# A change to a kernel

A Trainium2 kernel in Tile. Each change is traced through the code before it is run; then its result is given, and at the end why.

## The inputs

From the reference program:

~~~python
D_MODEL = 1024
BATCH = 1
SEQ = 256
DEPTH = 2
D_FF = 2816
DEEPNORM_ALPHA = (2.0 * DEPTH) ** 0.25
DEEPNORM_BETA = (8.0 * DEPTH) ** -0.25
LN_EPS = 1e-5
RMS_EPS = 1e-6
CONV_K = 4
GDN_QK_HEADS = 4
GDN_V_HEADS = 8
GDN_DK = 128
GDN_DV = 128
GDN_CHUNK = 64
GDN_QK_W = GDN_QK_HEADS * GDN_DK
GDN_V_W = GDN_V_HEADS * GDN_DV
GDN_CONV_DIM = 2 * GDN_QK_W + GDN_V_W
SSD_D_INNER = D_MODEL
SSD_HEADDIM = 64
SSD_HEADS = SSD_D_INNER // SSD_HEADDIM
SSD_GROUPS = 2
SSD_STATE = 128
SSD_CHUNK = 128
SSD_CONV_DIM = SSD_D_INNER + 2 * SSD_GROUPS * SSD_STATE
HYB_IN = GDN_CONV_DIM + GDN_V_W + 2 * GDN_V_HEADS + SSD_D_INNER + SSD_CONV_DIM + SSD_HEADS
HYB_OUT = GDN_V_W + SSD_D_INNER
NSA_HEADS = 16
NSA_GROUPS = 2
NSA_DK = 64
NSA_DV = 64
ROPE_DIM = NSA_DK // 4
ROPE_THETA = 500000.0
CMP_LEN = 32
CMP_STRIDE = 16
CMP_HIDDEN = 256
SEL_LEN = 64
SEL_TOPK = 8
SEL_LOCAL = 2
FORCE_SCORE = 1e4
WINDOW = 512
Q_BLOCK = 128
kernel_name = 'hybrid_gdn_ssd_nsa_macaron_deepnorm'
~~~

The reference program's inputs, by name, type and shape:

~~~text
x: float32 [1, 256, 1024]
positions: int32 [1, 256]
ln_g: float32 [2, 3, 1024]
ln_b: float32 [2, 3, 1024]
ffn_w_in: float32 [2, 2, 1024, 5632]
ffn_w_out: float32 [2, 2, 2816, 1024]
hyb_w_in: float32 [1, 1024, 5664]
gdn_conv_w: float32 [1, 4, 2048]
gdn_a_log: float32 [1, 8]
gdn_dt_bias: float32 [1, 8]
gdn_norm_w: float32 [1, 128]
ssd_conv_w: float32 [1, 4, 1536]
ssd_conv_b: float32 [1, 1536]
ssd_a_log: float32 [1, 16]
ssd_dt_bias: float32 [1, 16]
ssd_d: float32 [1, 16]
ssd_norm_w: float32 [1, 1024]
hyb_w_out: float32 [1, 2048, 1024]
nsa_w_in: float32 [1, 1024, 1840]
nsa_cmp_pos: float32 [1, 2, 32, 64]
nsa_cmp_w1: float32 [1, 2, 2048, 256]
nsa_cmp_w2: float32 [1, 2, 256, 64]
nsa_w_out: float32 [1, 1024, 1024]
~~~

## The kernel

This version passes the check below. Parts that the changes do not touch are left out, as marked.

~~~python
import math
from contextlib import ExitStack
import numpy as np
import concourse.bass as bass
import concourse.tile as tile
from concourse import mybir
F32 = mybir.dt.float32
F32R = mybir.dt.float32r
I32 = mybir.dt.int32
AF = mybir.ActivationFunctionType
OP = mybir.AluOpType
AX = mybir.AxisListType.X
AX2 = mybir.AxisListType.XY
PSUM = bass.MemoryType.PSUM
P = 128
T = 256
D = 1024
KD = D // P
DFF = 2816
ALPHA = (2.0 * 2) ** 0.25
LN_EPS = 1e-5
RAW, M4 = 4, 36
CAPS = {
    "raw": (RAW, "SB"), "m4": (M4, "SB"), "x": (2, "SB"),
    "cv": (3, "SB"),
    "ps": (2, bass.MemoryType.PSUM), "mp": (2, bass.MemoryType.PSUM), "acc": (4, bass.MemoryType.PSUM),
}
QUOTAS = {"M": None, "S": (8, 8), "Z": (4, 4), "L": (4, 4), "G": (4, 4), "P": (5, 5), "Q": (5, 5), "W": (12, 24)}
KEPT = ("L", "G")
SHARE = {"tensor": 1.0}
NSA_SB = (("acc",), ("acc", "ps"), ("ps",), ("ps",))
FIRST_BASE, FIRST_STEP, FIRST_X = 36, (2, 2), 1024
CATCH = 1
W_HYB, W_NSA = (60.0, 140.0, 25.0, 40.0, 15.0), (70.0, 60.0, 40.0, 20.0)
KEEP_WARM = 5500
def H3(t, h):
    return t.rearrange("p (h t) -> p h t", h=h)
DEBUG = None
TRACE = None
class Tl:
    def __init__(self, tag, shape, dtype, name, stream, quota, space):
        self.tag, self.shape, self.dtype, self.name = tag, list(shape), dtype, name
        self.stream, self.quota, self.space = stream, quota, space
        self.real = None
        self.acc = []
        self.left = 0
        self.end = 0.0
        self.order = None
        self.slot_free = None
    def view(self):
        n = 1
        for s in self.shape[1:]:
            n *= s
        return V(self, (), 0, self.shape[0], np.arange(n, dtype=np.int32).reshape(self.shape[1:]), self.dtype)
class V:
    def __init__(self, t, chain, p0, p1, ids, dtype):
        self.t, self.chain, self.p0, self.p1, self.ids, self.dtype = t, chain, p0, p1, ids, dtype
    @property
    def shape(self):
        return [self.p1 - self.p0] + list(self.ids.shape)
    def _new(self, step, ids, p0=None, p1=None, dtype=None):
        return V(self.t, self.chain + (step,), self.p0 if p0 is None else p0, self.p1 if p1 is None else p1, ids,
                 dtype or self.dtype)
    def __getitem__(self, key):
        k = key if isinstance(key, tuple) else (key,)
        a, b, st = k[0].indices(self.p1 - self.p0)
        assert st == 1
        return self._new(("get", key), self.ids[k[1:]], self.p0 + a, self.p0 + b)
    def rearrange(self, pat, **sizes):
        def toks(s):
            out, cur = [], None
            for w in s.replace("(", " ( ").replace(")", " ) ").split():
                if w == "(":
                    cur = []
                elif w == ")":
                    out.append(cur)
                    cur = None
                elif cur is None:
                    out.append([w])
                else:
                    cur.append(w)
            return out
        left, right = (toks(s) for s in pat.split("->"))
        assert left[0] == right[0] and len(left[0]) == 1
        dims = {}
        for grp, n in zip(left[1:], self.ids.shape, strict=True):
            known = 1
            free = None
            for w in grp:
                if w in sizes:
                    dims[w] = sizes[w]
                    known *= sizes[w]
                else:
                    assert free is None
                    free = w
            if free is not None:
                dims[free] = n // known
        names = [w for g in left[1:] for w in g]
        x = self.ids.reshape([dims[w] for w in names])
        x = x.transpose([names.index(w) for g in right[1:] for w in g])
        shape = []
        for g in right[1:]:
            n = 1
            for w in g:
                n *= dims[w]
            shape.append(n)
        return self._new(("re", pat, sizes), x.reshape(shape))
    def to_broadcast(self, shape):
        return self._new(("bc", list(shape)), np.broadcast_to(self.ids, shape[1:]))
    def bitcast(self, dt):
        return self._new(("bit", dt), self.ids, dtype=dt)
    def real(self):
        x = self.t.real
        for s in self.chain:
            if s[0] == "get":
                x = x[s[1]]
            elif s[0] == "re":
                x = x.rearrange(s[1], **s[2])
            elif s[0] == "bc":
                x = x.to_broadcast(s[1])
            else:
                x = x.bitcast(s[1])
        return x
class Op:
    __slots__ = ("eng", "fn", "args", "kw", "idx", "prio", "cost", "table", "deps", "succ", "ndep", "ready", "start",
                 "end", "alloc", "dense", "alts", "tiles", "nbytes", "quad", "port")
class Plan:
    SEM = 150.0
    LAT = {"tensor": dict(tensor=0.0, vector=197.0, scalar=197.0, gpsimd=224.0, sync=250.0),
           "vector": dict(tensor=202.0, vector=127.0, scalar=165.0, gpsimd=155.0, sync=120.0),
           "scalar": dict(tensor=217.0, vector=152.0, scalar=131.0, gpsimd=170.0, sync=150.0),
           "gpsimd": dict(tensor=203.0, vector=100.0, scalar=150.0, gpsimd=112.0, sync=150.0)}
    LATE = 84.0
    SWITCH = 1300.0
    def __init__(self):
        self.ops = []
        self.tiles = []
        self.base = 0
        self.gate = None
        for e in ("tensor", "vector", "scalar", "gpsimd", "sync"):
            setattr(self, e, _Eng(self, e))
    def tile(self, tag, shape, dtype, name, stream="", quota=None, space="SB"):
        t = Tl(tag, shape, dtype, name, stream, quota, space)
        self.tiles.append(t)
        return t.view()
    def add(self, eng, fn, args, kw, alts=None):
        op = Op()
        op.eng, op.fn, op.args, op.kw, op.idx = eng, fn, args, kw, len(self.ops)
# ... lines 149 to 194 left out
    def price(self, op, eng, fn, args, kw):
        def n(a):
            return a.ids.size
        ps = lambda a: isinstance(a, V) and a.t.space == bass.MemoryType.PSUM
        if eng == "tensor":
# ... lines 200 to 202 left out
            N, M = r.ids.size, l.ids.size
# ... lines 204 to 212 left out
        N = n(args[0]) if isinstance(args[0], V) else n(args[1])
        if isinstance(args[1] if len(args) > 1 else None, V):
            N = max(N, n(args[1]))
# ... lines 216 to 239 left out
    def latency(self, op, eng, to):
        late = eng == "tensor" and not op.quad and op.args[1].dtype != F32R and op.args[2].ids.size <= P
        return self.LAT[eng][to] + (self.LATE if late and to != "tensor" else 0.0)
    @staticmethod
    def quadrant(op):
        l, r = op.args[1:3]
        return l.p1 - l.p0 <= 64 or (op.fn != "transpose" and l.dtype != F32R and l.ids.size <= 64)
    @staticmethod
    def port(eng, fn, args):
        if eng == "gpsimd":
            return fn in ("tensor_tensor", "tensor_copy") and args[-1] is not OP.pow
        if eng != "vector":
            return False
        sb = [isinstance(a, V) and a.t.space == "SB" for a in args]
        if fn == "tensor_tensor":
            return sb[1] and sb[2]
        if fn == "scalar_tensor_tensor":
            return sb[1] and sb[3]
        return fn in ("tensor_copy", "tensor_scalar") and sb[0] and sb[1]
    TURN = 150.0
    TABLES = {"Exp": "exp", "Silu": "silu", "Sin": "silu"}
    def order(self, caps):
# ... lines 262 to 290 left out
        recent = []
        order = []
        left = len(ops)
        def pending_before(tag, stream, idx):
            for k, q in queues.items():
                if k[0] == tag and k[1] != stream and k[1] not in KEPT and heads[k] < len(q) and q[heads[k]].order < idx:
                    return True
            return False
        def release_ready(op):
            for e in [op.eng] + [a[0] for a in (op.alts or [])]:
                ready[e].append(op)
        def try_alloc(key):
            q = queues[key]
            while heads[key] < len(q):
                t = q[heads[key]]
                wait = blocked[key].get(id(t))
                if not wait:
                    return
                fs = free_slots[t.tag]
                if not fs:
                    return
                if t.quota is not None:
                    small, big = t.quota
                    lim = small if pending_before(t.tag, t.stream, t.order) else big
                    if live[key] >= lim:
                        return
                i = min(range(len(fs)), key=lambda j: fs[j])
                t.slot_free = fs.pop(i)
                live[key] += 1
                heads[key] += 1
                del blocked[key][id(t)]
                granted.append(t)
                for op in wait:
# ... lines 324 to 327 left out
        def try_tag(tag):
            n = -1
            while n != len(granted):
                n = len(granted)
                for k in queues:
                    if k[0] == tag:
                        try_alloc(k)
        def deps_done(op):
            for t in list(op.alloc or []):
                if t.slot_free is not None:
                    op.alloc.remove(t)
                    op.ready = max(op.ready, t.slot_free)
            if op.alloc:
                for t in op.alloc:
                    blocked[(t.tag, t.stream)].setdefault(id(t), []).append(op)
                for tag in {t.tag for t in op.alloc}:
                    try_tag(tag)
            else:
                release_ready(op)
# ... lines 347 to 430 left out
    def emit(self, tc, pools, order):
        nc = tc.nc
        count = 0
        with tc.manual_schedule():
            for eng, fn, args, kw in order:
                def res(a):
                    nonlocal count
                    if not isinstance(a, V):
                        return a
                    t = a.t
                    if t.real is None:
                        pool, bufs = pools[t.tag]
                        count += 1
                        t.real = pool.tile(t.shape, t.dtype, name=f"{t.name}_{count}", tag=t.tag)
                    return a.real()
                r = getattr(getattr(nc, eng), fn)(*[res(a) for a in args], **{k: res(a) for k, a in kw.items()})
                if DEBUG is not None:
                    DEBUG(r, eng, fn, args)
class _Eng:
    def __init__(self, plan, name):
        self._plan, self._name = plan, name
    def __getattr__(self, fn):
        return lambda *args, **kw: self._plan.add(self._name, fn, args, kw)
class _Gate:
    def __init__(self, plan, idx):
        self.plan, self.idx = plan, idx
    def __enter__(self):
        self.plan.gate = self.idx
    def __exit__(self, *a):
        self.plan.gate = None
class K:
    NT = 2
    LAG = 5
    def __init__(self, plan, ins, caps):
        self.nc = self.plan = plan
        self.i = ins
        self.caps = caps
        self.consts()
    def one(self, shape, name, dtype=F32, bufs=1):
        tag = "c_" + name
        self.caps.setdefault(tag, (bufs, "SB"))
        return self.plan.tile(tag, shape, dtype, name, stream="")
    def sm(self, shape, name, bufs=1, dtype=F32):
        n = 1
        for s in shape[1:]:
            n *= s
        if self.arena is None or self.arena[1] + n > 1024:
            self.arena = [self.m4(1024, "arena"), 0]
        t, o = self.arena
        self.arena[1] += n
        v = t[:shape[0], o:o + n]
        if dtype != F32:
            v = v.bitcast(dtype)
        if len(shape) > 2:
            names = "abcdef"[:len(shape) - 1]
            v = v.rearrange(f"p ({' '.join(names)}) -> p {' '.join(names)}", **dict(zip(names, shape[1:])))
        return v
    def m4(self, n, name, stream="M", dtype=F32):
        quota = QUOTAS[stream]
        return self.plan.tile("m4", [P, 1024], dtype, name, stream=stream, quota=quota)[:, :n]
    def pair(self, name):
        t = self.plan.tile("cv", [P, 2 * T], F32, name)
        return t[:, :T], t[:, T:]
    def bank(self, tag):
        return self.plan.tile(tag, [P, 512], F32, tag, space=bass.MemoryType.PSUM)
    def consts(self):
        nc = self.nc
        self.ones = self.one([P, P], "ones")
        nc.gpsimd.memset(self.ones, 1.0)
        def sel(name, op, cm, cj):
            m = self.one([P, P], name)
            nc.gpsimd.affine_select(m, self.ones, pattern=[[cj, P]], compare_op=op, fill=0.0, base=0,
                                    channel_multiplier=cm)
            return m
        self.zeros = self.one([P, P], "zeros")
        nc.gpsimd.memset(self.zeros, 0.0)
        self.ident = sel("ident", OP.is_equal, 1, -1)
        self.m_le = sel("m_le", OP.is_ge, -1, 1)
        self.m_lt = sel("m_lt", OP.is_gt, -1, 1)
        self.m_gt = sel("m_gt", OP.is_gt, 1, -1)
        self.m_gtr = self.one([P, P], "m_gtr", F32R)
        self.copy(self.m_gtr, self.m_gt)
        self.mhalf = self.one([P, 1], "mhalf")
        nc.vector.memset(self.mhalf, -0.5)
    def copy(self, out, in_):
        self.plan.add("scalar", "activation", (out, in_, AF.Copy), {}, alts=[("vector", "tensor_copy", (out, in_), {})])
    def zero(self, t):
        n = int(t.ids.size) // P
        if len(t.shape) == 3:
            t = t.rearrange("p a b -> p (a b)")
        self.nc.sync.dma_start(H3(t, n), self.zeros[:, None, :].to_broadcast([P, n, P]))
    def split(self, hi, lo, src):
        self.copy(hi, src)
        self.nc.vector.tensor_tensor(lo, src, hi.bitcast(F32), OP.subtract)
    def unit(self, srcs, parts):
        raw = self.plan.tile("raw", [P, 2048], F32, "raw", stream="W")
        for dst, src in srcs:
            self.nc.sync.dma_start(dst(raw), src)
        out = []
        for f in parts:
            v = f(raw)
            n = int(v.ids.size)
            shape = v.shape
            hi = self.m4(n, "whi", "W", F32R)
            lo = self.m4(n, "wlo", "W", F32R)
            if len(shape) == 3:
                hi, lo = (t.rearrange("p (a b) -> p a b", a=shape[1]) for t in (hi, lo))
            self.split(hi, lo, v)
            out.append((hi, lo))
        return out
    def unit_cols(self, w, c0, n):
        v3 = lambda r: r[:, :KD * n].rearrange("p (k n) -> p k n", k=KD)
        parts = [lambda r, e=e: v3(r)[:, :, e * P:(e + 1) * P] for e in range(n // P)]
        return self.unit([(v3, w[:, :, c0:c0 + n])], parts)
    def unit_rows(self, w, k0, nk, c0, n):
        v3 = lambda r: r[:, :nk * n].rearrange("p (k n) -> p k n", k=nk)
        g = min(nk, 1024 // n)
        out = self.unit([(v3, w[:, k0:k0 + nk, c0:c0 + n])],
                        [lambda r, e=e: v3(r)[:, e:e + g, :] for e in range(0, nk, g)])
        return [(hi[:, k, :], lo[:, k, :]) for hi, lo in out for k in range(g)]
    def tok_weights(self, w, c0, n):
        nk = 2048 // n
        out = []
        for k0 in range(0, KD, nk):
            out += self.unit_rows(w, k0, min(nk, KD), c0, n)
        return out
    def pair_weights(self, w, c0, c1, n):
        out = []
        for k0 in range(0, KD, 4):
            raw = self.plan.tile("raw", [P, 2048], F32, "raw", stream="W")
# ... lines 561 to 573 left out
    def mm3(self, out, a, b, start, stop):
        (ah, al), (bh, bl) = a, b
        mm = self.nc.tensor.matmul
        mm(out, ah, bh, start=start, stop=False)
        mm(out, ah, bl, start=False, stop=False)
        mm(out, al, bh, start=False, stop=stop)
    def new_x(self, name="x"):
        t = self.plan.tile("x", [P, KD, 2, 2, P], F32R, "x", stream="")
        return [t[:, :, 0], t[:, :, 1], t]
    def transpose_half(self, x, b, h, q, scale=None, c0=None):
        nc = self.nc
        c0 = q * 512 if c0 is None else c0
# ... lines 586 to 596 left out
    def xk(self, x, k):
        return tuple(x[e][:, k].rearrange("p b t -> p (b t)") for e in range(2))
    def xb(self, x, b, k):
        return x[0][:, k, b, :], x[1][:, k, b, :]
    def proj_two(self, x, w):
        ps = self.bank("ps")
        mm = self.nc.tensor.matmul
        for k in range(KD):
            mm(ps, w[0][:, k, :], x[2][:, k].rearrange("p h b t -> p (h b t)"), start=k == 0, stop=False)
        for k in range(KD):
            mm(ps[:, :T], w[1][:, k, :], self.xk(x, k)[0], start=False, stop=k == KD - 1)
        return ps
    def add_two(self, out, ps):
        self.nc.scalar.activation(out, ps[:, T:], AF.Copy)
        self.nc.vector.tensor_tensor(out, ps[:, :T], out, OP.add)
    def proj_steps(self, x, w, ps):
        for k in range(KD):
            self.mm3(ps, (w[0][:, k, :], w[1][:, k, :]), self.xk(x, k), k == 0, k == KD - 1)
            yield
# ... lines 616 to 636 left out
    def proj_tok(self, x, b, w, ps):
        for _ in self.proj_tok_steps(x, b, w, ps):
            pass
    def proj_tok_steps(self, x, b, w, ps):
        mm = self.nc.tensor.matmul
        for k in range(KD):
            xh, xl = self.xb(x, b, k)
            mm(ps, xh, w[k][0], start=k == 0, stop=False)
            mm(ps, xl, w[k][0], start=False, stop=False)
            yield
        for k in range(KD):
            mm(ps, self.xb(x, b, k)[0], w[k][1], start=False, stop=k == KD - 1)
            if k % 2:
                yield
    def late(self):
        return _Gate(self.plan, self.mark)
    def ln_params(self, l, j):
        g = self.m4(D, "lng", "W")
        bb = self.m4(D, "lnb", "W")
        for t, n in ((g, 'ln_g'), (bb, 'ln_b')):
            self.nc.sync.dma_start(t, self.i[n][l, j:j + 1, :].partition_broadcast(P).rearrange("p a d -> p (a d)"))
        return g, bb
    def layer_norm(self, b, acc, s, gb, x, last):
        nc, V = self.nc, self.nc.vector
# ... lines 661 to 680 left out
    def scale_h(self, b):
        for c in range(2):
            s = slice(c * 512, (c + 1) * 512)
            self.nc.scalar.activation(self.ah[b][:, s], self.ah[b][:, s], AF.Copy, scale=ALPHA)
    def out_terms(self, acc, terms, first, last, then):
        n = len(terms)
        def go(b, f, c):
            st, w = terms[f]
            cs = slice(c * 512, (c + 1) * 512)
            self.mm3(acc[b][c], st(b), (w[0][:, cs], w[1][:, cs]), first and f == 0, last and f == n - 1)
# ... lines 691 to 701 left out
    def accs(self):
        return [[self.bank("acc") for c in range(2)] for b in range(2)]
    def ffn(self, l, j, x, then):
# ... lines 705 to 707 left out
        acc = self.accs()
        NF = DFF // P
        NT = 1 if self.first else self.NT
        pairs = {}
        def gtiles(f):
            if f // 2 not in pairs:
                pairs[f // 2] = self.m4(1024, "g", "G", F32R).rearrange("p (a t) -> p a t", a=4)
            v = pairs[f // 2]
            return v[:, f % 2 * 2, :], v[:, f % 2 * 2 + 1, :]
        def out_mm(b, f, g, wo, cols=range(2)):
            for c in cols:
                cs = slice(c * 512, (c + 1) * 512)
                bs = slice(b * P, (b + 1) * P)
                self.mm3(acc[b][c], (g[0][:, bs], g[1][:, bs]), (wo[0][:, cs], wo[1][:, cs]), f == 0, f == NF - 1)
# ... lines 722 to 759 left out
        def flush(keep):
            while len(todo) > keep:
                f, g, wo = todo.pop(0)
                out_mm(0, f, g, wo)
                if f >= NF - self.LAG:
                    late.append((f, g, wo))
                else:
                    out_mm(1, f, g, wo)
# ... lines 768 to 800 left out
    def row(self, n, name, srcs):
        t = self.sm([P, n], name)
        o = 0
        for s in srcs:
            m = s.shape[-1]
            with self.late():
                self.nc.sync.dma_start(t[:, o:o + m], s.partition_broadcast(P).rearrange("p a d -> p (a d)"))
            o += m
        return t
    def level_masks(self):
        nc = self.nc
        lm = self.sm([P, 2, 32], "lm")
        for lev in (4, 5):
            n = 1 << lev
            nb = 32 // n
            for c in range(2):
                v = lm[c * 64:(c + 1) * 64, lev - 4, :].rearrange("p (j i) -> p j i", i=n)
                o = self.ones[c * 64:(c + 1) * 64, :32].rearrange("p (j i) -> p j i", i=n)
                nc.gpsimd.affine_select(v, o, pattern=[[-2 * n, nb], [0, n]], compare_op=OP.is_ge, fill=0.0,
                                        base=-n, channel_multiplier=1)
                nc.gpsimd.affine_select(v, v, pattern=[[2 * n, nb], [0, n]], compare_op=OP.is_ge, fill=0.0,
                                        base=2 * n - 1, channel_multiplier=-1)
        hm = self.sm([P, 2], "hm")
        nc.vector.tensor_reduce(hm, self.ident.rearrange("p (q a c) -> p a q c", a=2, c=16), AX2, OP.add)
        return lm, hm
    def conv_tile(self, ps, cw, off, n, c, bias, dst):
        nc = self.nc
        w = lambda k: cw[:, off + k * n + c:off + k * n + c + 1]
        cv, src = self.pair("cv")
        nc.scalar.activation(src, ps, AF.Copy)
        if bias is None:
            nc.scalar.activation(cv, src, AF.Copy, scale=w(3))
        else:
            nc.scalar.activation(cv, src, AF.Identity, scale=w(3), bias=bias)
        for d in (1, 2, 3):
            nc.vector.scalar_tensor_tensor(cv[:, d:], src[:, :T - d], w(3 - d), cv[:, d:], OP.mult, OP.add)
        nc.scalar.activation(dst, cv, AF.Silu)
    def sigmoid(self, dst, src):
        V = self.nc.vector
        V.tensor_scalar(dst, src, -1.0, 87.0, OP.mult, OP.min)
        self.nc.scalar.activation(dst, dst, AF.Exp)
        V.tensor_scalar(dst, dst, 1.0, None, OP.add)
        V.reciprocal(dst, dst)
    def decays(self, g, dst, stream, bank):
        nc = self.nc
        for q in range(2):
            bm = self.m4(1024, "bm", stream, F32R).rearrange("p (e h t) -> p e h t", e=2, h=4)
            for e in range(2):
                nc.gpsimd.affine_select(bm[:, e], g[e][:, q * 4:q * 4 + 4, None].to_broadcast([P, 4, P]),
                                        pattern=[[0, 4], [1, P]], compare_op=OP.is_ge, fill=0.0, base=0,
                                        channel_multiplier=-1)
            ps = self.bank(bank)
            for e in range(2):
                nc.tensor.matmul(ps, self.m_gtr, bm[:, e].rearrange("p h t -> p (h t)"), start=e == 0, stop=e == 1)
            nc.scalar.activation(dst[:, q * 4:q * 4 + 4, :], H3(ps, 4), AF.Exp)
    def z_gate(self, x, w_in, c0, zs):
        ws = [self.tok_weights(w_in, c0 + c * 512, 512) for c in range(2)]
        for b in range(2):
            for c in range(2):
                ps = self.bank("ps")
                self.proj_tok(x, b, ws[c], ps)
                self.nc.scalar.activation(zs[b][:, c * 512:(c + 1) * 512], ps, AF.Silu)
    def z_gate_steps(self, x, w_in, c0, zs, gated):
        for c in range(2):
            w = self.tok_weights(w_in, c0 + c * 512, 512)
            for b in range(2):
                ps = self.bank("ps")
                for k in range(KD):
                    self.mm3(ps, self.xb(x, b, k), w[k], k == 0, k == KD - 1)
                    yield
                z = zs[b][:, c * 512:(c + 1) * 512]
                self.nc.scalar.activation(z, ps, AF.Copy)
                self.nc.scalar.activation(z, z, AF.Silu)
            gated.append(c)
    def hybrid(self, x, then):
        self.arena = None
        nc, i = self.nc, self.i
        V = nc.vector
# ... lines 879 to 881 left out
        two = lambda t: t.rearrange("p (h r) -> p h r", r=2)
# ... lines 883 to 906 left out
        ps = self.bank("ps")[:32, :T]
# ... lines 908 to 914 left out
        sm = self.sm([P, 2, 32], "smg")
        self.copy(sm, H3(pt[:, :64], 2))
        nc.scalar.activation(rate, rate, AF.Exp)
        beta = self.sm([P, 2, 8], "beta")
        self.sigmoid(beta, sm[:, :, 0:8])
# ... lines 920 to 924 left out
        V.scalar_tensor_tensor(t1, xs, -1.0, xs, OP.mult, OP.max)
        nc.scalar.activation(t1, t1, AF.Exp, scale=-1.0)
        V.tensor_scalar(t2, t1, 2.0, None, OP.add)
        V.reciprocal(t2, t2)
        V.tensor_tensor(t1, t1, t2, OP.mult)
        V.tensor_tensor(t2, t1, t1, OP.mult)
        V.tensor_scalar(sp, t2, 2.0 / 19, 2.0 / 17, OP.mult, OP.add)
        for n in (15, 13, 11, 9, 7, 5, 3, 1):
            V.tensor_tensor(sp, sp, t2, OP.mult)
            V.tensor_scalar(sp, sp, 2.0 / n, None, OP.add)
        V.tensor_tensor(sp, sp, t1, OP.mult)
        V.scalar_tensor_tensor(sp, xs, 0.0, sp, OP.max, OP.add)
        g = self.sm([P, 2, 24], "g24")
        V.scalar_tensor_tensor(g, sp, -1.0, rate[:, None, :].to_broadcast([P, 2, 24]), OP.mult, OP.mult)
        gh, gl = (self.sm([P, 2, 24], n, dtype=F32R) for n in ("gh", "gl"))
        V.tensor_copy(gh, g)
        V.tensor_tensor(gl, g, gh.bitcast(F32), OP.subtract)
        g2 = [gh, gl]
        pg = self.bank("mp")
        gf = g.rearrange("p b h -> p (b h)")
        for n, m in enumerate((self.m_le, self.m_gt, self.ones)):
            nc.tensor.matmul(pg[:, n * 48:(n + 1) * 48], m, gf, start=True, stop=True)
        E = self.sm([P, 3, 2, 24], "E")
        nc.scalar.activation(E.rearrange("p a b h -> p (a b h)"), pg[:, :144], AF.Exp)
        eg, ek = E[:, 0], E[:, 1]
        kT = H3(self.m4(1024, "kT"), 4)
        qT = H3(self.m4(1024, "qT"), 4)
        def gdn_conv(dests, banks=("ps", "ps")):
            for n in range(0, len(dests), 2):
                w = self.unit_cols(w_in, dests[n][0] * P, 256)
                for e in range(2):
                    c, dst = dests[n + e]
                    ps = self.bank(banks[e])[:, :T]
                    yield from self.proj_steps(x, w[e], ps)
                    self.conv_tile(ps, cw, 0, 16, c, None, dst)
        for _ in gdn_conv([(4 + n, kT[:, n, :]) for n in range(4)] + [(n, qT[:, n, :]) for n in range(4)], ("ps", "acc")):
            pass
        pn = self.bank("mp")[:64, :T]
        for n, src in enumerate((kT, qT)):
            sq = H3(self.m4(1024, "sq"), 4)
            nc.scalar.activation(sq, src, AF.Square)
            for h in range(4):
                o, c = n * 4 + h, h % 2
                nc.tensor.matmul(pn[c * 32:(c + 1) * 32], one_of[:, 31 - o:63 - o], sq[:, h, :],
                                 start=n == 0 and h < 2, stop=n == 1 and h > 1, tile_position=(0, c * 32))
        snT = self.sm([64, T], "snT")
        self.copy(snT, pn)
        pn = self.bank("mp")
        for b in range(2):
            nc.tensor.transpose(pn[:, b * 64:(b + 1) * 64], snT[:, b * P:(b + 1) * P], self.ident[:64, :64])
# ... lines 975 to 977 left out
        for c in range(2):
            V.tensor_scalar(ss.rearrange("p b n (h two) -> p two b (n h)", two=2)[:, c],
                            H3(pn[:, :128], 2)[:, :, c * 33:c * 33 + 8].rearrange("p b (o two) -> p two b o", two=2)[:, 0],
                            1e-6, None, OP.add)
        nc.gpsimd.tensor_tensor(fl(rn), fl(ss), self.mhalf.to_broadcast([P, 16]), OP.pow)
# ... lines 983 to 987 left out
        V.tensor_scalar(rq, rn[:, :, 1, :], 128.0 ** -0.5, None, OP.mult)
        bp = self.sm([P, 2, 8], "bp")
        for b in range(2):
            V.tensor_tensor(two(bp[:, b, :]), two(beta[:, b, :]), rk2[:, b, :, None].to_broadcast([P, 4, 2]), OP.mult)
        bcT = xT = snw = None
        oT, blk, vts = [None, None], [], [None, None]
        over, turned, gated = [], [], []
        def delta():
            for b in range(2):
                tb = slice(b * P, (b + 1) * P)
                DT = H3(self.m4(1024, f"DT{b}"), 8)
                self.decays([t[:, b, 0:8] for t in g2], DT, "M", "acc")
                pk, pq = self.bank("acc"), self.bank("acc")
                for h in range(4):
                    nc.tensor.matmul(pk[:, h * P:(h + 1) * P], kT[:, h, tb], kT[:, h, tb], start=True, stop=True)
                    nc.tensor.matmul(pq[:, h * P:(h + 1) * P], kT[:, h, tb], qT[:, h, tb], start=True, stop=True)
                kq = self.m4(1024, "kq")
                km, qm = H3(kq[:, :512], 4), H3(kq[:, 512:], 4)
                V.tensor_tensor(km, H3(pk, 4), self.m_lt[:, None, :].to_broadcast([P, 4, P]), OP.mult)
                V.tensor_tensor(qm, H3(pq, 4), self.m_le[:, None, :].to_broadcast([P, 4, P]), OP.mult)
                AT = H3(self.m4(1024, f"AT{b}"), 8)
                yield
                for h in range(8):
                    V.scalar_tensor_tensor(AT[:, h, :], DT[:, h, :], bp[:, b, h:h + 1], km[:, h // 2, :], OP.mult, OP.mult)
                d4 = DT.rearrange("p (h r) t -> p h r t", r=2)
                V.tensor_tensor(d4, d4, qm[:, :, None, :].to_broadcast([P, 4, 2, P]), OP.mult)
                blk.append(dict(attnT=DT, AT=AT))
            QS = [slice(32 * Q, 32 * Q + 32) for Q in range(4)]
            sw = [self.m4(1024, f"sw{n}") for n in range(2)]
            z5 = lambda t: t.rearrange("p (r a b h) -> p r a b h", r=16, a=2, b=2)
            a4 = lambda t: t.rearrange("p (r a c) -> p r a c", r=16, a=2)
            Z, Zt = sw[0][:, :512], sw[0][:, 512:]
            Ab, W, tmp = (sw[1][:, o:o + 256].rearrange("p (r c) -> p r c", c=16) for o in (512, 768, 0))
            self.zero(W)
            nc.gpsimd.affine_select(W, W, pattern=[[1, 16], [-1, 16]], compare_op=OP.not_equal, fill=1.0, base=0,
                                    channel_multiplier=0)
            for b in range(2):
                yield
                for Q in range(4):
                    self.copy(z5(Z)[QS[Q], :, :, b, :].rearrange("p r a h -> p h a r"),
                              blk[b]['AT'][QS[Q], :, QS[Q]].rearrange("p h (a r) -> p h a r", a=2))
            V.transpose(Zt, Z)
            V.tensor_scalar(Ab, a4(Zt)[:, :, 0, :], hm[:, 0:1], None, OP.mult)
            V.scalar_tensor_tensor(Ab, a4(Zt)[:, :, 1, :], hm[:, 1:2], Ab, OP.mult, OP.add)
            for j in range(15):
                u = tmp[:, j + 1:, :j + 1]
                V.tensor_tensor(u, Ab[:, j + 1:, j, None].to_broadcast([P, 15 - j, j + 1]),
                                W[:, j, None, :j + 1].to_broadcast([P, 15 - j, j + 1]), OP.mult)
                V.tensor_tensor(W[:, j + 1:, :j + 1], W[:, j + 1:, :j + 1], u, OP.subtract)
                yield
            for e in range(2):
                V.tensor_scalar(a4(Z)[:, :, e, :], W, hm[:, e:e + 1], None, OP.mult)
            V.transpose(Zt, Z)
            for b, d in enumerate(blk):
                Y = H3(self.m4(1024, f"Y{b}"), 8)
                self.zero(Y)
                XT = self.m4(1024, f"XT{b}")
# ... lines 1045 to 1058 left out
            CP = [slice(0, 64), slice(64, 128)]
# ... lines 1060 to 1111 left out
            S = None
            neg = self.sm([P, 8], "neg")
            V.tensor_scalar(neg, eg[:, 1, 0:8], -1.0, None, OP.mult)
            for b, d in enumerate(blk):
# ... lines 1116 to 1138 left out
                if b == 0:
                    S = H3(self.m4(1024, "S"), 8)
# ... lines 1141 to 1148 left out
            for b, d in enumerate(blk):
# ... lines 1150 to 1187 left out
                turned.append(b)
        def space():
            nonlocal bcT, xT, snw
            vT = [H3(self.m4(1024, f"vT{n}"), 4) for n in range(2)]
# ... lines 1192 to 1220 left out
        def gate():
            yield from self.z_gate_steps(x, w_in, 3088, zs, gated)
        def space2():
# ... lines 1224 to 1226 left out
            for q in range(2):
                while len(over) <= q:
                    yield 'wait'
                cols = slice(q * 512, (q + 1) * 512)
                hs = slice(8 + q * 8, 16 + q * 8)
                xds, ys = (self.m4(1024, f"{n}{q}", "S").rearrange("p (b c) -> p b c", b=2) for n in ("xdt", "y"))
                S0 = None
                for b in range(2):
                    tb = slice(b * P, (b + 1) * P)
                    xdt, y = xds[:, b], ys[:, b]
                    yield
                    pt = self.bank("mp")
                    for c in range(4):
                        nc.tensor.transpose(pt[:, c * P:(c + 1) * P], xT[q][:, c, tb], self.ident)
                    V.tensor_tensor(hv(xdt), hv(pt), sp[:, b, hs, None].to_broadcast([P, 8, 64]), OP.mult)
                    V.tensor_tensor(hv(y), hv(pt), dsk[:, q * 8:q * 8 + 8, None].to_broadcast([P, 8, 64]), OP.mult)
                    pc = self.bank("mp")
                    nc.tensor.matmul(pc[:, :P], bcT[:, q, tb], bcT[:, 2 + q, tb], start=True, stop=True)
                    cb = self.sm([P, P], "cb", bufs=2)
                    V.tensor_tensor(cb, pc[:, :P], self.m_le, OP.mult)
                    G = H3(self.m4(1024, "G", "S"), 8)
                    yield
                    self.decays([t[:, b, 8 + q * 8:16 + q * 8] for t in g2], G, "S", "mp")
                    V.tensor_tensor(G, G, cb[:, None, :].to_broadcast([P, 8, P]), OP.mult)
                    yield
                    ps = self.bank("mp")
                    for h in range(8):
                        nc.tensor.matmul(ps[:, h * 64:(h + 1) * 64], G[:, h, :], xdt[:, h * 64:h * 64 + 64], start=True, stop=True)
                    V.tensor_tensor(y, y, ps, OP.add)
                    if b == 1:
                        yield
                        po = self.bank("mp")
                        nc.tensor.matmul(po, bcT[:, 2 + q, tb], S0, start=True, stop=True)
                        t = self.m4(512, "yo", "S")
                        V.tensor_tensor(hv(t), hv(po), eg[:, 1, hs, None].to_broadcast([P, 8, 64]), OP.mult)
                        V.tensor_tensor(y, y, t, OP.add)
                    else:
                        V.tensor_tensor(hv(xdt), hv(xdt), ek[:, 0, hs, None].to_broadcast([P, 8, 64]), OP.mult)
                        S0 = self.m4(512, "S0", "S")
                        yield
                        pt = self.bank("mp")
                        nc.tensor.transpose(pt[:, :P], bcT[:, q, tb], self.ident)
                        bt = self.sm([P, P], "bt")
                        self.copy(bt, pt[:, :P])
                        yield
                        ps = self.bank("mp")
                        nc.tensor.matmul(ps, bt, xdt, start=True, stop=True)
                        self.copy(S0, ps)
                    while len(gated) <= q:
                        yield 'wait'
# ... lines 1277 to 1288 left out
        acc = []
# ... lines 1290 to 1308 left out
    def rope_tables(self):
        nc, V = self.nc, self.nc.vector
# ... lines 1311 to 1328 left out
        M = 1.5 * 2.0 ** 23
        self.cs = []
# ... lines 1331 to 1346 left out
    def tt(self, out, a, b, op):
        self.plan.add("gpsimd", "tensor_tensor", (out, a, b, op), {}, alts=[("vector", "tensor_tensor", (out, a, b, op), {})])
    def rope(self, x, b, heads):
        c, s = (t[:, b, None, :].to_broadcast([P, heads, 8]) for t in self.cs)
        x1, x2 = x[:, :, 0:8], x[:, :, 8:16]
        tmp = self.sm([P, 4, 8, 8], "rtmp", bufs=2)
        a, d, e, f = (tmp[:, n, :heads, :] for n in range(4))
        self.tt(a, x1, c, OP.mult)
        self.tt(d, x2, s, OP.mult)
        self.tt(e, x2, c, OP.mult)
        self.tt(f, x1, s, OP.mult)
        self.tt(x1, a, d, OP.subtract)
        self.tt(x2, e, f, OP.add)
    def nsa(self, x, then):
        self.arena = None
        nc, i = self.nc, self.i
        V = nc.vector
        w_in = i['nsa_w_in'][0].rearrange("(k p) n -> p k n", p=P)
        BIG = 2.0 ** 100
# ... lines 1366 to 1378 left out
        def chunk(r):
            out = []
            for k0, nk in ((0, 6), (6, 2)):
                v3 = lambda t, nk=nk: t[:, :nk * 280].rearrange("p (k n) -> p k n", k=nk)
                ks = slice(k0, k0 + nk)
                parts = self.unit([(lambda t, v3=v3: v3(t)[:, :, 0:256], w_in[:, ks, 1280 + r * 256:1536 + r * 256]),
                                   (lambda t, v3=v3: v3(t)[:, :, 256:280], w_in[:, ks, 1792 + r * 24:1816 + r * 24])],
                                  [lambda t, v3=v3, e=e: v3(t)[:, e:min(e + 3, nk), :] for e in range(0, nk, 3)])
                out += [(hi[:, k, :], lo[:, k, :]) for hi, lo in parts for k in range(hi.shape[1])]
            return out
# ... lines 1389 to 1392 left out
        def kv(b):
            for r in range(2):
                ps = self.bank("ps")
                yield from self.proj_tok_steps(x, b, ws[r], ps[:, :280])
                nc.scalar.activation(ktok[:, b, r, :, 0, :], H3(ps[:, :128], 2), AF.Copy)
                self.copy(vtok[:, b, r, :], ps[:, 128:256])
                self.copy(gat[:, b, r * 24:(r + 1) * 24], ps[:, 256:280])
        mz = H3(self.m4(512, "mz"), 4)
        nc.gpsimd.memset(mz, 0.0)
        nc.gpsimd.affine_select(mz, mz, pattern=[[0, 4], [-1, P]], compare_op=OP.is_ge, fill=-BIG, base=0,
                                channel_multiplier=1)
# ... lines 1404 to 1412 left out
        def blk(name, w):
            m = self.sm([P, P // w], name)
            nc.gpsimd.affine_select(m, self.ones[:, :P // w], pattern=[[-w, P // w]], compare_op=OP.is_ge, fill=0.0,
                                    base=0, channel_multiplier=1)
            nc.gpsimd.affine_select(m, m, pattern=[[w, P // w]], compare_op=OP.is_ge, fill=0.0,
                                    base=w - 1, channel_multiplier=-1)
            return m
# ... lines 1420 to 1451 left out
        def keys(b):
            self.rope(ktok[:, b, :, :, 0, :].rearrange("p r g d -> p (r g) d"), b, 4)
            nc.gpsimd.tensor_copy(ktok[:, b, :, :, 1, :], ktok[:, b, :, :, 0, :])
            pt = self.bank("mp")
            for r in range(2):
                for g in range(2):
                    o = (g * 2 + r) * P
                    nc.tensor.transpose(pt[:, o:o + P], ktok[:, b, r, g].rearrange("p c d -> p (c d)"), self.ident)
            tb = slice(b * P, (b + 1) * P)
            self.split(kd[0][:, :, :, tb], kd[1][:, :, :, tb], pt.rearrange("p (g r t) -> p g r t", g=2, r=2))
        wq = self.tok_weights(w_in, 0, 512)
        done = set()
        def wait(*what):
            while not done.issuperset(what):
                yield 'wait'
        def dense():
            for b in range(2):
                yield from kv(b)
                if b == 1:
                    yield from compress_in()
                yield from queries(0, wq, [b])
                keys(b)
                self.sigmoid(gat[:, b], gat[:, b])
                done.add(("k", b))
                self.scale_h(b)
                yield
            yield from queries(1, self.tok_weights(w_in, 512, 512), range(2))
        kcb = self.sm([P, 2, 2, 16], "kcb")
        vbd = self.m4(1024, "vbd").rearrange("p (g n d) -> p g n d", g=2, n=8)
        F = self.m4(1024, "F").rearrange("p (v g t) -> p v g t", v=2, g=2)
        X = self.m4(1024, "X").rearrange("p (v k g c) -> p v k g c", v=2, k=16, g=2)
# ... lines 1483 to 1566 left out
        HALF = [slice(0, 64), slice(64, 128)]
        SB, turn = NSA_SB, [0]
        def attend(g, b):
            N = (b + 1) * P
            per = 2 - b
            gv = gat[:, b, :].rearrange("p (h two r) -> p two r h", two=2, r=3)
            PT = {}
# ... lines 1574 to 1595 left out
                        tiles.append(self.m4(1024, "P", "P").rearrange("p (h r t) -> p h r t", r=2, t=N))
# ... lines 1597 to 1642 left out
        def attention():
            for g in range(2):
                for b in range(2):
                    yield from wait(("k", b), ("q", g, b))
                    yield from attend(g, b)
                    done.add(("o", g, b))
        def compressed():
            yield from compress()
            for b in range(2):
                yield from wait(("q", 0, b), ("q", 1, b))
                yield from cmp_probs(b)
        w_out = i['nsa_w_out'][0].rearrange("(k p) n -> p k n", p=P)
        acc = []
        def term(t):
            parts = self.unit_rows(w_out, 2 * t, 2, 0, D)
            return [((lambda b, k=2 * t + e: self.xb(oT, b, k)), parts[e]) for e in range(2)]
# ... lines 1659 to 1674 left out
    def run(self, stages):
# ... lines 1676 to 1680 left out
        def spin(*heads):
            for n in heads:
                nc.tensor.matmul(warm[:, :n * P], self.ones, self.ones[:, None, :].to_broadcast([P, n, P]),
                                 start=True, stop=True)
        spin(4, 2)
        for b in range(2):
# ... lines 1687 to 1695 left out
            self.ah[b] = h
        self.plan.base = 0
        for n, (kind, l, j, idx) in enumerate(stages):
            last = n == len(stages) - 1
            state = {}
            def then(b, acc, s, state=state, last=last, l=l, idx=idx):
                if b == 0:
                    state['x'] = None if last else self.new_x()
                    state['gb'] = self.ln_params(l, idx)
                self.layer_norm(b, acc, s, state['gb'], state['x'], last)
            if kind == 'ffn':
                self.ffn(l, j, x, lambda b, acc: then(b, acc, 0.5))
            elif kind == 'hyb':
                self.hybrid(x, lambda b, acc: then(b, acc, 1.0))
            else:
                self.nsa(x, lambda b, acc: then(b, acc, 1.0))
            x = state['x']
STAGES = [('ffn', 0, 0, 0), ('hyb', 0, 0, 1), ('ffn', 0, 1, 2), ('ffn', 1, 0, 0), ('nsa', 1, 0, 1), ('ffn', 1, 1, 2)]
def program(tc, ctx, ins, stages):
    caps = dict(CAPS)
    plan = Plan()
    K(plan, ins, caps).run(stages)
    order = plan.order({k: n for k, (n, _) in caps.items()})
    pools = {}
    for tag, (n, space) in caps.items():
        kw = dict(space=PSUM) if space == bass.MemoryType.PSUM else {}
        pools[tag] = (ctx.enter_context(tc.tile_pool(name="t_" + tag, bufs=n, **kw)), n)
    plan.emit(tc, pools, order)
    return plan
_INS = ['x', 'positions', 'ln_g', 'ln_b', 'ffn_w_in', 'ffn_w_out', 'hyb_w_in', 'gdn_conv_w', 'gdn_a_log',
        'gdn_dt_bias', 'gdn_norm_w', 'ssd_conv_w', 'ssd_conv_b', 'ssd_a_log', 'ssd_dt_bias', 'ssd_d',
        'ssd_norm_w', 'hyb_w_out', 'nsa_w_in', 'nsa_cmp_pos', 'nsa_cmp_w1', 'nsa_cmp_w2', 'nsa_w_out']
def kernel(**inputs):
    import concourse.bacc as bacc
    from concourse.bass_utils import run_bass_kernel_spmd
    nc = bacc.Bacc("TRN2", target_bir_lowering=False, num_devices=1, dynamic_dma_scratch_size=4096)
    arrays, ins = {}, {}
    for name in _INS:
        a = np.ascontiguousarray(inputs[name])
        if a.dtype.kind in "iu":
            a = a.astype(np.int64)
        arrays[f"in_{name}_dram"] = a
        ins[name] = nc.dram_tensor(f"in_{name}_dram", a.shape, mybir.dt.from_np(a.dtype), kind="ExternalInput").ap()
    ins['out'] = nc.dram_tensor("out_0_dram", (1, T, D), F32, kind="ExternalOutput").ap()
    with tile.TileContext(nc) as tc, ExitStack() as ctx:
        program(tc, ctx, ins, STAGES)
    r = run_bass_kernel_spmd(nc, [arrays], core_ids=[0])
    return r.results[0]["out_0_dram"]
~~~

## The check

Each version is built for the chip and then run in the instruction-level simulator with its race detector on. The run must end, and the outputs must be finite and agree with the reference within bounds. A version can fail by a data race, a semaphore race, a deadlock, NaN or inf, wrong values, a read of memory that it has not written, or a refusal by the build. The simulator fills memory that was never written with NaN and refuses most reads of bytes that still belong to an earlier tile. Tile gives a tile its slot at its first write; tiles of one tag take their slots in the order in which the code first writes them, while other ready work may be reordered; a deadlock over slots is found when the kernel is built.

## Change 1, to the kernel above

~~~diff
--- before.py
+++ after.py
@@ -23,6 +23,7 @@
 CAPS = {
     "raw": (RAW, "SB"), "m4": (M4, "SB"), "x": (2, "SB"),
     "cv": (3, "SB"),
+    "dr": (1, bass.MemoryType.DRAM),
     "ps": (2, bass.MemoryType.PSUM), "mp": (2, bass.MemoryType.PSUM), "acc": (4, bass.MemoryType.PSUM),
 }
 QUOTAS = {"M": None, "S": (8, 8), "Z": (4, 4), "L": (4, 4), "G": (4, 4), "P": (5, 5), "Q": (5, 5), "W": (12, 24)}
@@ -107,6 +108,10 @@
         return self._new(("re", pat, sizes), x.reshape(shape))
     def to_broadcast(self, shape):
         return self._new(("bc", list(shape)), np.broadcast_to(self.ids, shape[1:]))
+    def spread(self, n):
+        v = self._new(("all", n), self.ids)
+        v.n = n
+        return v
     def bitcast(self, dt):
         return self._new(("bit", dt), self.ids, dtype=dt)
     def real(self):
@@ -118,6 +123,8 @@
                 x = x.rearrange(s[1], **s[2])
             elif s[0] == "bc":
                 x = x.to_broadcast(s[1])
+            elif s[0] == "all":
+                x = x.partition_broadcast(s[1]).rearrange("p a b -> p (a b)")
             else:
                 x = x.bitcast(s[1])
         return x
@@ -508,8 +515,6 @@
         self.m_le = sel("m_le", OP.is_ge, -1, 1)
         self.m_lt = sel("m_lt", OP.is_gt, -1, 1)
         self.m_gt = sel("m_gt", OP.is_gt, 1, -1)
-        self.m_gtr = self.one([P, P], "m_gtr", F32R)
-        self.copy(self.m_gtr, self.m_gt)
         self.mhalf = self.one([P, 1], "mhalf")
         nc.vector.memset(self.mhalf, -0.5)
     def copy(self, out, in_):
@@ -841,18 +846,11 @@
         self.nc.scalar.activation(dst, dst, AF.Exp)
         V.tensor_scalar(dst, dst, 1.0, None, OP.add)
         V.reciprocal(dst, dst)
-    def decays(self, g, dst, stream, bank):
+    def decays(self, cum, r0, cs, dst):
         nc = self.nc
-        for q in range(2):
-            bm = self.m4(1024, "bm", stream, F32R).rearrange("p (e h t) -> p e h t", e=2, h=4)
-            for e in range(2):
-                nc.gpsimd.affine_select(bm[:, e], g[e][:, q * 4:q * 4 + 4, None].to_broadcast([P, 4, P]),
-                                        pattern=[[0, 4], [1, P]], compare_op=OP.is_ge, fill=0.0, base=0,
-                                        channel_multiplier=-1)
-            ps = self.bank(bank)
-            for e in range(2):
-                nc.tensor.matmul(ps, self.m_gtr, bm[:, e].rearrange("p h t -> p (h t)"), start=e == 0, stop=e == 1)
-            nc.scalar.activation(dst[:, q * 4:q * 4 + 4, :], H3(ps, 4), AF.Exp)
+        nc.sync.dma_start(dst.rearrange("p h t -> p (h t)"), cum[r0:r0 + 8, :].spread(P))
+        for h in range(8):
+            nc.scalar.activation(dst[:, h, :], dst[:, h, :], AF.Exp, bias=cs[:, h:h + 1])
     def z_gate(self, x, w_in, c0, zs):
         ws = [self.tok_weights(w_in, c0 + c * 512, 512) for c in range(2)]
         for b in range(2):
@@ -936,17 +934,20 @@
         V.scalar_tensor_tensor(sp, xs, 0.0, sp, OP.max, OP.add)
         g = self.sm([P, 2, 24], "g24")
         V.scalar_tensor_tensor(g, sp, -1.0, rate[:, None, :].to_broadcast([P, 2, 24]), OP.mult, OP.mult)
-        gh, gl = (self.sm([P, 2, 24], n, dtype=F32R) for n in ("gh", "gl"))
-        V.tensor_copy(gh, g)
-        V.tensor_tensor(gl, g, gh.bitcast(F32), OP.subtract)
-        g2 = [gh, gl]
         pg = self.bank("mp")
         gf = g.rearrange("p b h -> p (b h)")
         for n, m in enumerate((self.m_le, self.m_gt, self.ones)):
             nc.tensor.matmul(pg[:, n * 48:(n + 1) * 48], m, gf, start=True, stop=True)
+        nc.tensor.matmul(pg[:48, 384:512], gf, self.m_le, start=True, stop=True)
         E = self.sm([P, 3, 2, 24], "E")
         nc.scalar.activation(E.rearrange("p a b h -> p (a b h)"), pg[:, :144], AF.Exp)
         eg, ek = E[:, 0], E[:, 1]
+        cs = self.sm([P, 2, 24], "cs")
+        V.tensor_scalar(cs.rearrange("p b h -> p (b h)"), pg[:, :48], -1.0, None, OP.mult)
+        cT = self.sm([48, P], "cT")
+        V.tensor_copy(cT, pg[:48, 384:512])
+        cum = self.plan.tile("dr", [48, P], F32, "cum", space=bass.MemoryType.DRAM)
+        nc.sync.dma_start(cum, cT)
         kT = H3(self.m4(1024, "kT"), 4)
         qT = H3(self.m4(1024, "qT"), 4)
         def gdn_conv(dests, banks=("ps", "ps")):
@@ -996,7 +997,7 @@
             for b in range(2):
                 tb = slice(b * P, (b + 1) * P)
                 DT = H3(self.m4(1024, f"DT{b}"), 8)
-                self.decays([t[:, b, 0:8] for t in g2], DT, "M", "acc")
+                self.decays(cum, b * 24, cs[:, b, 0:8], DT)
                 pk, pq = self.bank("acc"), self.bank("acc")
                 for h in range(4):
                     nc.tensor.matmul(pk[:, h * P:(h + 1) * P], kT[:, h, tb], kT[:, h, tb], start=True, stop=True)
@@ -1007,10 +1008,12 @@
                 V.tensor_tensor(qm, H3(pq, 4), self.m_le[:, None, :].to_broadcast([P, 4, P]), OP.mult)
                 AT = H3(self.m4(1024, f"AT{b}"), 8)
                 yield
-                for h in range(8):
-                    V.scalar_tensor_tensor(AT[:, h, :], DT[:, h, :], bp[:, b, h:h + 1], km[:, h // 2, :], OP.mult, OP.mult)
+                V.tensor_tensor(AT.rearrange("p (h r) t -> p h r t", r=2), km[:, :, None, :].to_broadcast([P, 4, 2, P]),
+                                two(bp[:, b, :])[:, :, :, None].to_broadcast([P, 4, 2, P]), OP.mult)
+                V.scalar_tensor_tensor(AT, DT, 1.0, AT, OP.min, OP.mult)
                 d4 = DT.rearrange("p (h r) t -> p h r t", r=2)
-                V.tensor_tensor(d4, d4, qm[:, :, None, :].to_broadcast([P, 4, 2, P]), OP.mult)
+                for r in range(2):
+                    V.scalar_tensor_tensor(d4[:, :, r, :], d4[:, :, r, :], 1.0, qm, OP.min, OP.mult)
                 blk.append(dict(attnT=DT, AT=AT))
             QS = [slice(32 * Q, 32 * Q + 32) for Q in range(4)]
             sw = [self.m4(1024, f"sw{n}") for n in range(2)]
@@ -1246,8 +1249,8 @@
                     V.tensor_tensor(cb, pc[:, :P], self.m_le, OP.mult)
                     G = H3(self.m4(1024, "G", "S"), 8)
                     yield
-                    self.decays([t[:, b, 8 + q * 8:16 + q * 8] for t in g2], G, "S", "mp")
-                    V.tensor_tensor(G, G, cb[:, None, :].to_broadcast([P, 8, P]), OP.mult)
+                    self.decays(cum, b * 24 + 8 + q * 8, cs[:, b, hs], G)
+                    V.scalar_tensor_tensor(G, G, 1.0, cb[:, None, :].to_broadcast([P, 8, P]), OP.min, OP.mult)
                     yield
                     ps = self.bank("mp")
                     for h in range(8):
@@ -1718,7 +1721,7 @@
     order = plan.order({k: n for k, (n, _) in caps.items()})
     pools = {}
     for tag, (n, space) in caps.items():
-        kw = dict(space=PSUM) if space == bass.MemoryType.PSUM else {}
+        kw = dict(space=dict(PSUM=PSUM, DRAM=bass.MemoryType.DRAM)[space]) if space != "SB" else {}
         pools[tag] = (ctx.enter_context(tc.tile_pool(name="t_" + tag, bufs=n, **kw)), n)
     plan.emit(tc, pools, order)
     return plan
~~~

### Trace

1. The diff, in order:
   - `CAPS` gains tag `dr`, one DRAM slot.
   - `V.spread` adds a chain step "all" that keeps `p0`, `p1` and `ids`. `real()` maps it to `partition_broadcast` plus a flatten.
   - `m_gtr` (SBUF, 512 B per partition) and its copy go.
   - `decays` becomes one DMA from `cum` plus eight Exp activations with bias `cs`. Its `bm` tiles and banks go.
   - In `hybrid`, `gh`, `gl` and `g2` go. A matmul into `pg[:48, 384:512]`, the tiles `cs` and `cT`, and the DRAM tile `cum` come in.
   - `delta` and `space2` call the new `decays` and clamp with `OP.min`.
   - `program` looks the memory space up in a dict.

2. Are the old and new exponents equal? The old matmul took `m_gt[j, s]`, 1 for j > s, against `bm[j, h, t]`, g_j for t >= j. That sums g over s < j <= t, so it equals cum_t - cum_s for t >= s, and 0 for t < s. In the new code `m_le[j, i]` is 1 for i >= j, so `pg[:, :48]` holds inclusive sums per token and column. `gf.T @ m_le` holds the same sums with columns on partitions. The bias is `-1.0` times the first. Token s = 3, t = 5 gives cum_5 - cum_3 = g_4 + g_5, the same number.

3. Row indices. `gf` flattens `(b h)` with 24 per block, so row b*24 + h is column h of block b. The delta net reads rows 0..7 for b = 0 and 24..31 for b = 1, with `cs[:, b, 0:8]`. The second path reads `b * 24 + 8 + q * 8`: 8..15 at (0, 0), and 40..47 at (1, 1), the last of 48. There `hs` is `slice(16, 24)`, which agrees with 40 - 24 = 16. In bounds.

4. PSUM bank `pg`. The three old products use columns 0..143 and the new one 384..511 on partitions 0..47; 512 fp32 columns are exactly one bank. Each matmul has `start=True, stop=True`. The Trainium skill's PSUM page says the start flag clears written-bits over the bank in the quadrants written, but not data, and no group here accumulates later. The data of columns 0..143 survives. Reads by `scalar` (E) and `vector` (`cs`, `cT`) share the bank with each other and with the matmuls; they are accesses to one Tile tensor, so Tile serializes same-bank pairs of engines. No collision follows.

5. Are the operands legal? The new matmul has fp32 stationary [128, 48] and moving [128, 128], output at partition 0. `cT` is a [48, 128] copy out of PSUM, with one PSUM input. `cs` takes an SBUF output from a PSUM input. Neither DMA touches PSUM: `cum` from `cT` is SBUF to DRAM, and the spread read is DRAM to SBUF. Eight rows of 128 elements broadcast to 128 partitions and flattened give [128, 1024], equal to `dst.rearrange("p h t -> p (h t)")`. The source repeats, the destination does not.

6. Who writes `cum` before the first spread read? `nc.sync.dma_start(cum, cT)` writes all 48 rows, recorded as p0 = 0, p1 = 48. The read is a slice of the same `Tl`, and `spread` leaves its p0, p1 and ids, so it overlaps the write in the planner's terms. A DMA's write and a later DMA's read of the same bytes on one queue are not ordered by the queue, so here a semaphore must stand between them. `cum` is a pool tile and Tile tracks read-after-write on it; that wait comes from Tile. The bytes of `add` that record dependencies are left out.

7. In-place Exp. The DMA fills `dst`, then each h reads and writes its own 128 columns with `bias=cs[:, h:h + 1]`, a [128, 1] operand. `conv_tile` already passes bias and scale views by keyword, and `emit` resolves `kw` through `res`. Eight columns, h = 0, 3, 7, have no overlap.

8. Masked half. For t < s the exponent is positive: with g summing to -100 between t and s, Exp returns about e^100, which is inf in fp32. Does inf reach a product with zero? In `delta`, `V.scalar_tensor_tensor(AT, DT, 1.0, AT, OP.min, OP.mult)` clamps to 1 first and then multiplies by the masked `AT`, giving 0. `d4` is clamped the same way for r = 0 and 1, with `qm`. `G` is clamped before `cb`. No printed line multiplies the unclamped tile. Whether the inf arises at all depends on data not printed, and the check names finite outputs; inside the kernel it dies at the `min`. A stop on an intermediate inf remains a risk.

9. The `AT` order. The first write is `km` broadcast [128, 4, 2, 128] times `bp` as [128, 4, 2, 1] broadcast. Head 5 is h = 2, r = 1, using `km[:, 2]` and `bp` 5, the same as `h // 2` and `h` before. The second instruction reads `DT` before the in-place clamp of `d4`, and both are on `vector` with Tile's dependencies; `d4` writes after `AT` reads. For valid t >= s, g <= 0, so `min` leaves the value alone apart from rounding on the diagonal.

10. Precision. The old path used high and low float32r parts. The new one subtracts two fp32 sums; at magnitude 200 one rounding is near 1e-5, a relative change of 1e-5 in the exponential. Small.

11. Slots and space. `cs` (48) and `cT` (128) replace `gh` and `gl` (96 together), 80 more arena columns of 1024. At worst one more arena tile is taken, which cannot be counted because some `sm` calls are left out. Against that, two `bm` tiles per call leave `m4`, and under stream "S" the limit of 8 is relieved. `decays` no longer needs `acc` or `mp` banks. `dr` has one slot and one tile. No cycle is introduced by the printed lines.

12. The dict in `program`. Keys are the names `PSUM` and `DRAM`, while `space` is `bass.MemoryType.PSUM`. Does the lookup hit? It does if those members compare and hash as their names; no printed line settles it, so it stays an unclosed doubt and not a finding.

13. Removed names. `m_gtr` and `g2` have no remaining printed use. Lines left out in `hybrid` could use them, which cannot be judged.

14. Weighing. No printed line gives wrong values, a missing wait or a cycle. The riskiest new access is the spread read of `cum`, closed by Tile's tracking of the pool tile written whole by `nc.sync.dma_start(cum, cT)`. The residual doubts are the intermediate overflow, bounded by `OP.min`, and the dict key. The forecast is a pass.

Verdict before the run: it passes the check (chance of passing: 66 in 100).

### Result

The version produced NaN or inf.

~~~text
NonfiniteError: dt.float32@DT1_388_2490_set+640:[[1024, 128], [1, 128]]_acted has 319 nonfinite elements, 1.947021484375%
~~~

## Trying a fix

Step 8 found it: `DT1` is the tile of block b = 1, and offset 640 with `[1, 128]` is head 5 as `decays` writes it. Its 319 nonfinite of 16384 elements are the Exp outputs themselves, stopped before any `OP.min`. The exponent must be capped at 0 first, for `G` too.

~~~diff
--- before.py
+++ after.py
@@ -850,6 +850,7 @@
         nc = self.nc
         nc.sync.dma_start(dst.rearrange("p h t -> p (h t)"), cum[r0:r0 + 8, :].spread(P))
-        for h in range(8):
-            nc.scalar.activation(dst[:, h, :], dst[:, h, :], AF.Exp, bias=cs[:, h:h + 1])
+        nc.vector.tensor_tensor(dst, dst, cs[:, :, None].to_broadcast([P, 8, P]), OP.add)
+        nc.vector.tensor_scalar(dst, dst, 0.0, None, OP.min)
+        nc.scalar.activation(dst, dst, AF.Exp)
     def z_gate(self, x, w_in, c0, zs):
         ws = [self.tok_weights(w_in, c0 + c * 512, 512) for c in range(2)]
~~~

The sum is capped at 0 before Exp, so masked entries give at most 1 and valid ones keep their value; both callers share the lines. The operand forms already occur in the kernel, and no tile or bank is added. The remaining risks are a changed planner order, the bounds on values after subtracting two fp32 sums, and a later fault that the stop at `DT1` hid. The cap closes the shown fault fully, so a pass is likely. Chance of passing: 85 in 100.

The patched version passed the check.

The run confirms that with the exponent capped at 0 the build, the simulator and the value bounds all pass, for `DT` and `G` alike; the patched version was not run on a chip. The patch removes the inf at its source. It gives up the bias fused into Exp for two `vector` passes, and leaves the later `OP.min` with 1.0 needless in `AT`, `d4` and `G`.

## Why change 1 failed

An Exp needs an exponent that is bounded above on every element it computes, discarded ones included, because the check rejects a nonfinite Exp result at the instruction that writes it. Here g is never positive, so cum_t - cum_s is at least 0 for t < s, and past about 88.7 fp32 Exp overflows.

Before the change, `affine_select` zeroed g_j for t < j and `m_gtr` summed over j > s. For t < s the exponent was therefore 0, and the mask met a 1.

On a chip (not run), each printed use takes `OP.min` with 1.0 before the multiply, so an inf becomes 1 and the mask gives 0. By the code only the checker objects.

The trace in hindsight. Step 8 reached the place and left it only as a risk. It computed that "Exp returns about e^100, which is inf in fp32", then wrote that "the check names finite outputs; inside the kernel it dies at the `min`". The check also lists "NaN or inf" among the failures without limiting it to outputs.

It was right that the size of the exponent depends on "data not printed", but the code gave a hint: without overflow, a masked product is finite times 0, and valid entries have exponents of at most 0 up to rounding. A clamp at 1.0 is needed essentially only where Exp may overflow, so its presence suggested that overflow was possible. Step 14 then listed this as a residual doubt and named the `cum` read as the riskiest access.

The dict doubt of step 12 is settled: the failing version was built and ran as far as the Exp on `DT1`, so the lookup hits. The pass of the patched version, which keeps the `cum` write and read, bears out steps 3, 6 and 10, and step 13's doubt about left-out uses of `m_gtr` and `g2` falls away.

To carry over. When a change replaces masking before an Exp with a clamp or mask after it, check the exponent's sign and size on the discarded half: under a check that rejects nonfinite intermediates, a later `min` comes too late.
